# A change to a kernel

A Trainium2 kernel in Tile. Each change is traced through the code before it is run; then its result is given, and at the end why.

## The inputs

From the reference program:

~~~python
D_MODEL = 1024
BATCH = 1
SEQ = 1024
DEPTH = 1
DEC_BATCH = 1
DEC_SEQ = 64
PAST_LEN = 512
CHUNK = 64
Q_BLOCK = 128
NORM_EPS = 1e-6
SSM_D_INNER = 2 * D_MODEL
SSM_HEAD_DIM = 64
SSM_HEADS = SSM_D_INNER // SSM_HEAD_DIM
SSM_GROUPS = 4
SSM_HEADS_PER_GROUP = SSM_HEADS // SSM_GROUPS
SSM_D_STATE = 128
SSM_CONV = 4
SSM_CONV_DIM = SSM_D_INNER + 2 * SSM_GROUPS * SSM_D_STATE
DT_MIN = 1e-3
DT_MAX = 1e-1
ATT_HEADS = 8
ATT_HEAD_DIM = 64
ATT_QK_WIDTH = 2 * ATT_HEADS * ATT_HEAD_DIM
ATT_V_WIDTH = ATT_HEADS * 2 * ATT_HEAD_DIM
ROPE_THETA = 500000.0
ROT_DIM = ATT_HEAD_DIM // 4
D_FF = 2816
FFN_CONV = 3
IN_SIZES = (SSM_D_INNER, SSM_CONV_DIM, SSM_HEADS, ATT_QK_WIDTH, ATT_QK_WIDTH, ATT_V_WIDTH, D_MODEL, D_MODEL)
IN_WIDTH = sum(IN_SIZES)
kernel_name = "hybrid_ssd_diffattn_convffn_stream_step"
~~~

The reference program's inputs, by name, type and shape:

~~~text
x_prompt: float32 [1, 1024, 1024]
x_sample: float32 [1, 64, 1024]
cache_k: float32 [1, 1, 512, 16, 64]
cache_v: float32 [1, 1, 512, 8, 128]
state_ssm: float32 [1, 1, 32, 64, 128]
state_ssm_conv: float32 [1, 1, 3, 3072]
state_ffn_conv: float32 [1, 1, 2, 2816]
norm_mix_w: float32 [1, 1024]
w_in: float32 [1, 1024, 10272]
ssm_conv_w: float32 [1, 4, 3072]
ssm_conv_b: float32 [1, 3072]
ssm_dt_bias: float32 [1, 32]
ssm_a_log: float32 [1, 32]
ssm_d: float32 [1, 32]
ssm_norm_w: float32 [1, 2048]
q_norm_w: float32 [1, 64]
k_norm_w: float32 [1, 64]
lambda_q1: float32 [1, 64]
lambda_k1: float32 [1, 64]
lambda_q2: float32 [1, 64]
lambda_k2: float32 [1, 64]
subln_w: float32 [1, 128]
w_branch_ssm: float32 [1, 2048, 1024]
w_branch_attn: float32 [1, 1024, 1024]
w_out: float32 [1, 1024, 1024]
norm_ffn_w: float32 [1, 1024]
w_up: float32 [1, 1024, 5632]
ffn_conv_w: float32 [1, 3, 2816]
ffn_conv_b: float32 [1, 2816]
w_down: float32 [1, 2816, 1024]
~~~

## The kernel

This version passes the check below. Parts that the changes do not touch are left out, as marked.

~~~python
import math
from itertools import chain
from contextlib import ExitStack
import concourse.bass as bass
import concourse.tile as tile
from concourse import mybir
from concourse._compat import with_exitstack
F32 = mybir.dt.float32
R32 = mybir.dt.float32r
AF = mybir.ActivationFunctionType
ALU = mybir.AluOpType
AX = mybir.AxisListType
PSUM = bass.MemoryType.PSUM
DRAM = bass.MemoryType.DRAM
P = 128
D = 1024
KT = D // P
TP, TS = 1024, 64
T = TP + TS
# ... lines 20 to 26 stand in the diff
LAMBDA_INIT = 0.8 - 0.6 * math.exp(0.0)
NEG = -1.0e30
DFF = 2816
FT = DFF // P
NORM = (128, 256, 192, 192, 192, 128)
LN_EXP = "natural_log_exp_and_others"
DOWN = (6, 8, 8)
ORD = (0, 1, 5, 2, 3, 4, 6)
QW = T // 4
ROWS = dict(fa=4, fb=4, fu=4, fs=2, fp=3, fh=2)
# ... lines 37 to 46 left out
LEAD = 2
APART = 2
ROOTS = ((0, 1), (1, 3), (3, 6), (6, 9))
QUICK = 400
AT = 4
# ... lines 52 to 58 stand in the diff
ZR = 3
LAST = 200
FIRST = 4
ATT_STEPS = 0.45
SCAN_STEPS = 1.5
# ... lines 64 to 70 stand in the diff
N_PRM = 836
@with_exitstack
def hybrid_layer(ctx: ExitStack, tc: tile.TileContext, xT, xt, prm, cst, rope, wvd, win, wbs, wba, wout, wup, wdn,
                 ckT, cv, st0, yT, kT, v, ssm, conv, ffn):
    nc = tc.nc
    V, S, G, PE = nc.vector, nc.scalar, nc.gpsimd, nc.tensor
    act = S.activation
    load = nc.sync.dma_start
# ... lines 79 to 82 left out
    q_st, k_st = (scratch(n, [2 * D, T]) for n in ("q_st", "k_st"))
    q_r, k_r = (scratch(n, [D, T]) for n in ("q_r", "k_r"))
    c_st = scratch("c_st", [2 * D, PAST])
    p_sc = {n: scratch(f"p_{n}", [4 * P, HT]) for n in ("t3", "t1", "t4", "b22", "b12")}
    m_sc, n_sc = scratch("m_sc", [D, T]), scratch("n_sc", [D, T])
    x_sc = scratch("x_sc", [3 * D, T])
    o_sc, y_sc = scratch("o_sc", [2 * D, T]), scratch("y_sc", [3 * D, T])
    z_sc, g_sc = scratch("z_sc", [2 * D, T]), scratch("g_sc", [2 * D, T])
    a_sc = scratch("a_sc", [9, 32, P])
    r_sc = scratch("r_sc", [9, P])
    h_sc = scratch("h_sc", [DFF, T])
    t_sc = scratch("t_sc", [DFF, T])
# ... lines 95 to 101 left out
    pm = ctx.enter_context(tc.tile_pool(name="pm", bufs=2, space=PSUM))
    more, at_bank = (None, 0), 0
    def acc(w):
        nonlocal at_bank
        pool, n = more
        at_bank = (at_bank + 1) % (n + 2)
        pool, tag = (pool, "mx") if at_bank < n else (pm, "mm")
        t = pool.tile([P, 512], F32, name=tag, tag=tag)
        return t[:, :w]
    wp = tc.alloc_tile_pool(name="wp", bufs=1, side="right")
    extra, turn, ahead, quick = None, 0, AHEAD_IN, QUICK
    def weight_tiles(k, m, pool=None):
        nonlocal turn
        if pool is None:
            turn = (turn + 1) % 3
        p, b = (pool, 1) if pool is not None else (extra, 1) if extra is not None and turn == 0 else (wp, 2)
        w = p.tile([P, WMAX], F32, name="w_f", tag="w_f", bufs=b)
        hi = p.tile([P, WMAX], R32, name="w_hi", tag="w_hi", bufs=b)
        lo = p.tile([P, WMAX], R32, name="w_lo", tag="w_lo", bufs=b)
        return [t[:, : k * m].rearrange("p (k m) -> p k m", k=k) for t in (w, hi, lo)]
    def weights(block, k, m, pool=None):
        w, hi, lo = weight_tiles(k, m, pool)
        with tc.high_priority(ahead):
            load(out=w, in_=block.rearrange("p (k m) -> p k m", k=k))
            S.copy(hi, w)
            V.tensor_tensor(out=lo, in0=w, in1=hi, op=ALU.subtract)
        return hi, lo
    def product(ps, terms):
        n = len(terms)
        for i, (a_hi, a_lo, b_hi, b_lo) in enumerate(terms):
            PE.matmul(ps, a_hi, b_hi, start=i == 0, stop=False)
            PE.matmul(ps, a_hi, b_lo, start=False, stop=False)
            PE.matmul(ps, a_lo, b_hi, start=False, stop=i == n - 1)
    def product_over(ps, w_hi, w_lo, rows_of):
        product(ps, [(w_hi[:, k], w_lo[:, k], *rows_of[k]) for k in range(KT)])
    def project(block, evac):
        w_hi, w_lo = weights(block, KT, P)
        for (c, w), rows_of in zip(CH, plain):
            ps = acc(w)
# ... lines 141 to 144 left out
    def units_of(name, s, at=None):
        pool = un1 if (at or name)[0] == "b" else un2
        return [pool.tile([P, 4, W2[s]], R32, name=f"{name}{s}{x}", tag=f"{at or name}{s}{x}") for x in range(2)]
    def k_rows(parts, c, s):
        return [[t[:, k % 4] for t in parts[f"b{k // 4 + 1}{c + 1}", s]] for k in range(KT)]
    def branch(stage, side, src, wts, gates, adds, out, step=1):
        def next_to(m, c, w):
            tiles = []
            for d, r0 in ([(g_sc, gates)] if gates is not None else []) + [(d, 0) for d in adds]:
# ... lines 154 to 158 left out
        if gates is not None and not adds:
            ready = {(m, c): next_to(m, c, w) for c, w in CH[:3] for m in TURNS[0]}
        parts = []
        for i, (c, w) in enumerate(CH):
            tiles = {(f"b{h + 1}{i // 2 + 1}", i % 2): units_of(f"b{h + 1}{i // 2 + 1}", i % 2) for h in range(2)}
            parts.append(k_rows(tiles, i // 2, i % 2))
            for k in range(0, KT, step):
                if stage is None:
                    for u, t in enumerate(tiles[f"b{k // 4 + 1}{i // 2 + 1}", i % 2]):
                        load(out=t.bitcast(F32),
                             in_=src[D * u + P * k : D * u + P * (k + step), c : c + w].rearrange("(k p) t -> p k t", p=P))
                else:
# ... lines 171 to 173 left out
                    S.copy(hi, t)
# ... lines 175 to 200 left out
        for _ in gen:
# ... lines 202 to 216 left out
    xn = [[xn_pool.tile([P, KT, w], R32, name=f"xn_{u}{x}", tag=f"{u}{x}") for u in ("hi", "lo")] for x, (c, w) in enumerate(WIDE)]
    rr = tc.alloc_tile_pool(name="rr", bufs=1)
    rrow, rt = rr.tile([P, T], F32, name="rrow"), rr.tile([9, P], F32, name="rt")
# ... lines 220 to 223 left out
    def stat(w):
        t = ps1.tile([P, 512], F32, name="st", tag="st")
        return t[:, :w]
# ... lines 227 to 233 left out
        load(out=par[:, :O_CW], in_=prm[:, :O_CW])
        V.tensor_scalar_mul(par[:, :O_CW], par[:, :O_CW], -1.0)
    load(out=par[:, O_DTB:O_AL], in_=prm[:, O_DTB:O_AL])
    def plain_rows():
        c = 0
        for x, w in enumerate(NORM):
            xc = nx.tile([P, KT, max(NORM)], F32, name="xc", tag="xc", bufs=4)
# ... lines 241 to 244 left out
            for k in range(KT):
                hi, lo = (t[:, k, c % 384 : c % 384 + w] for t in xn[c // 384])
                act(hi, xc[:, k, :w], AF.Copy, scale=col(O_MIX + k))
                V.scalar_tensor_tensor(lo, xc[:, k, :w], col(O_MIX + k), hi, ALU.mult, ALU.subtract)
# ... lines 249 to 253 left out
    def token_roots():
        V.memset(rtok, 1.0)
        for a, b in ROOTS:
            for i in range(a, b):
                n = min(P, T - i * P)
                t = nx.tile([P, D], F32, name="xt", tag="xt", bufs=9)
                load(out=t[:n], in_=xt[P * i : P * i + n, :])
                act(t[:n], t[:n], AF.Square, accum_out=rtok[:n, i : i + 1])
            rstd_of(nx, rtok[:, a:b], rtok[:, a:b], b - a, "nt", 1.0 / D, 9)
# ... lines 263 to 265 left out
    def values(f, w2, dt=None):
        m = 256 if dt is None else 272
        for i in range(9):
            n = min(P, T - i * P)
            ps = acc(m)[:n]
            hi, lo = (t[:, :, P * (i % 3) : P * (i % 3) + n] for t in xn[i // 3])
            product(ps, [(hi[:, k], lo[:, k], *w2[k]) for k in range(KT)])
            vo = staged("vo")[:, :256]
            with tc.high_priority(quick or ahead):
                act(vo[:n], ps[:, :256], AF.Copy, scale=rtok[:n, i : i + 1])
                if dt is not None:
# ... lines 277 to 283 left out
    with tc.high_priority(QUICK):
        for u, by in enumerate((1, 2)):
# ... lines 286 to 288 left out
        for u, by in enumerate((1, 2)):
            w, hi, lo = w2[u]
            for k in range(0, 4, by):
                for _ in range(by):
                    next(more_rows)
                S.copy(hi[:, k : k + by], w[:, k : k + by])
                V.tensor_tensor(out=lo[:, k : k + by], in0=w[:, k : k + by], in1=hi[:, k : k + by], op=ALU.subtract)
# ... lines 296 to 304 left out
    for _ in range(LEAD):
        next(two[0])
    two.append(values(1, by_k([weights(wvd[2 + u], 4, 272, p) for u, p in enumerate((extra, first))]), dtw))
# ... lines 308 to 310 left out
    for i in range(8):
        for u in two:
            next(u, None)
        if i == 3:
# ... lines 315 to 317 left out
            for a, b, by in ((O_SN, O_SN + 4 * ZS, -1.0), (O_SN + 4 * ZS, O_D, -0.5), (O_QN, O_FW, -1.0)):
# ... lines 319 to 324 left out
    more = s1.enter_context(tc.tile_pool(name="psx", bufs=5, space=PSUM)), 5
# ... lines 326 to 330 left out
    un1 = tc.alloc_tile_pool(name="xq", bufs=1, side="right")
# ... lines 332 to 334 left out
    ps = stat(P)
    PE.matmul(ps[:9], rtok, ident, start=True, stop=True)
    S.copy(rt, ps[:9])
    load(out=r_sc, in_=rt)
    load(out=rrow, in_=r_sc.rearrange("a b -> (a b)")[:T].unsqueeze(0).to_broadcast([P, T]))
    w2 = [weights(win[B_V + u], 4, 256) for u in range(2)]
    third = values(2, by_k(w2))
    places = units_of("b22", 0), units_of("b22", 1)
# ... lines 343 to 359 stand in the diff
        S.copy(hi, src)
        V.tensor_tensor(out=lo, in0=src, in1=hi, op=ALU.subtract)
    def cols(s):
        return slice(O2[s], O2[s] + W2[s])
# ... lines 364 to 368 left out
    def raw_row(name):
        return raw.tile([P, T], F32, name=name, tag="raw", bufs=RAW)
    def rooted(k):
        x = [raw_row("xr") for _ in range(2)]
# ... lines 373 to 377 left out
        (b11, b12), (b21, b22), (t1, t2), (t3, t4) = ((y[:, :HT], y[:, HT:]) for y in (*x, t, u))
        def put(n, src):
            for s in range(2):
                split(*(y[:, k] for y in parts[n, s]), src[:, cols(s)])
        put("b11", b11)
        V.tensor_tensor(out=t1, in0=b12, in1=b11, op=ALU.subtract)
        put("b21", b21)
        yield
        V.tensor_tensor(out=t2, in0=b22, in1=t1, op=ALU.subtract)
        V.tensor_tensor(out=t3, in0=b22, in1=b12, op=ALU.subtract)
        V.tensor_tensor(out=t4, in0=b21, in1=t2, op=ALU.subtract)
        put("t2", t2)
# ... lines 390 to 392 left out
    def steps():
        four = [raw_row(n) for n in ("da", "af")]
        da, e, t = (four[0][:, 288 * i : 288 * (i + 1)].rearrange("p (a b) -> p a b", b=32) for i in range(3))
        tail = raw_row("dt2")
        t2 = tail[:, :288].rearrange("p (a b) -> p a b", b=32)
        u = dtw
        act(e, u, AF.Abs)
        act(e, e, AF.Exp, scale=-1.0)
        V.tensor_scalar_add(t, e, 2.0)
        V.reciprocal(t, t)
        V.tensor_tensor(out=t, in0=t, in1=e, op=ALU.mult)
        V.tensor_tensor(out=t2, in0=t, in1=t, op=ALU.mult)
        V.tensor_scalar(e, t2, 1.0 / 17, None, ALU.mult)
        for n in (15, 13, 11, 9, 7, 5, 3):
            V.scalar_tensor_tensor(e, e, 1.0 / n, t2, ALU.add, ALU.mult)
        V.scalar_tensor_tensor(e, e, 1.0, t, ALU.add, ALU.mult)
        V.tensor_scalar_max(u, u, 0.0)
        V.scalar_tensor_tensor(dt_tok, e, 2.0, u, ALU.mult, ALU.add)
        an = tail[:, 288:320]
        act(an, par[:, O_AL : O_AL + 32], AF.Exp)
# ... lines 413 to 422 stand in the diff
        act(dtw, dtw, AF.Exp)
# ... lines 424 to 430 stand in the diff
            V.tensor_copy(af[:, c : c + w], pf[:32, :w])
# ... lines 432 to 441 stand in the diff
    raw.release()
    st.release()
    rr.release()
    xn_pool.release()
    un2 = tc.alloc_tile_pool(name="xd", bufs=1)
    rows_l = tc.alloc_tile_pool(name="rl", bufs=1)
# ... lines 448 to 455 stand in the diff
    def left_parts(blocks, early=None, by=G, order=(0, 1, 2, 3)):
        a = []
        for src in blocks:
            w = wp.tile([P, WMAX], F32, name="w_f", tag="w_f", bufs=2)
            n = src.shape[1] // 2
            load(out=w[:, : 2 * n], in_=src)
            a += [w[:, :n], w[:, n : 2 * n]]
        q11, q12, q21, q22 = a
        s1, s2 = (row("fs", x)[:, :n] for x in ("ws1", "ws2"))
        by.tensor_tensor(out=s1, in0=q21, in1=q22, op=ALU.add)
# ... lines 466 to 472 stand in the diff
            t = [wp.tile([P, WMAX], R32, name=x, tag=x, bufs=2) for x in ("w_hi", "w_lo")]
            for i, src in enumerate((s1, q22)):
                hi, lo = (x[:, 512 * i : 512 * i + n] for x in t)
                split(hi, lo, src)
                yield 4 + i, (hi, lo)
        if early is not None:
# ... lines 479 to 481 left out
        for p in order:
            if p == 4:
                yield from shared()
            elif early is None or p > 2:
                if p == 3:
                    by.tensor_tensor(out=q21, in0=q11, in1=q21, op=ALU.subtract)
                yield p, own((q11, s2, q12, q21)[p])
        if 4 not in order:
            yield from shared()
        by.tensor_tensor(out=s2, in0=q12, in1=s2, op=ALU.subtract)
        hi, lo = (wp.tile([P, WMAX], R32, name=x, tag=x, bufs=2)[:, :n] for x in ("w_hi", "w_lo"))
        split(hi, lo, s2)
        yield 6, (hi, lo)
    def more_left(f):
        x = next(coming, None)
        if x is not None:
# ... lines 498 to 503 stand in the diff
    def plain_left(n):
        hi, lo = weights(blocks_of(n)[0], KT, P)
        return [t.rearrange("p k m -> p (k m)") for t in (hi, lo)]
    def in_parts(n, early=None):
        return left_parts(blocks_of(n), early, V if n < 2 else G)
    def load_part(n, at=None):
        for s in range(2):
            hi, lo = parts[n, s] = units_of(n, s, at)
            load(out=lo.bitcast(F32), in_=p_sc[n].rearrange("(k p) t -> p k t", p=P)[:, :, cols(s)])
            split(hi, lo, lo.bitcast(F32))
    def in_pair(n):
        kind, j = INPUT[n]
        u1, u2 = (row("fu", x) for x in ("u1", "u2"))
        banks, out = {}, {}
        def pile(key, p, s, start):
            if start:
                banks[key, s] = acc(W2[s])
            ps, w, b = banks[key, s], left[n][p], parts[PARTS[p], s]
            for k in range(4):
                c = slice(P * k, P * (k + 1))
                for i, (x, y) in enumerate(((0, 0), (0, 1), (1, 0))):
                    PE.matmul(ps, w[x][:, c], b[y][:, k], start=start and k == i == 0, stop=k == 3 and i == 2,
                              skip_group_check=not start)
            return ps
        def to(r, c, s):
            if (r, c) not in out:
                out[r, c] = row("fp", "pre")
            a, w = O2[s], W2[s]
# ... lines 532 to 535 left out
            m = TP - HT - a
            return [(out[r, c][:, 3 + a : 3 + a + m], slice(0, m)), (out[r, c][:, 6 + a + m : 6 + a + w], slice(m, w))]
        def conv(r, c):
            f, pre, m = 2 * j + r, out[r, c], TP - HT
            n = HT if c == 0 else HT + 3
            if c == 0:
                G.memset(pre[:, 0:3], 0.0)
            else:
                G.tensor_copy(pre[:, 0:3], out[r, 0][:, HT : HT + 3])
                G.tensor_copy(pre[:, m + 3 : m + 6], par[:, O_CS + 3 * f : O_CS + 3 * f + 3])
                G.tensor_copy(conv_o[:, f, 0:3], pre[:, m : m + 3])
                G.tensor_copy(conv_o[:, f, 3:6], pre[:, HT + 3 : HT + 6])
            cw = lambda i: col(O_CW + 4 * f + i)
            cc = row("fc", "cc")
# ... lines 550 to 553 left out
            if c == 0:
                load(out=x_sc[P * f : P * (f + 1), :HT], in_=cc[:, :HT])
            else:
                load(out=x_sc[P * f : P * (f + 1), HT:TP], in_=cc[:, :m])
                load(out=x_sc[P * f : P * (f + 1), TP:], in_=cc[:, m + 3 : HT + 3])
        def done(r, c):
            cs = slice(HT * c, HT * (c + 1))
# ... lines 561 to 567 left out
            t = out[r, c][:, :HT]
# ... lines 569 to 571 left out
            else:
                if kind not in squares:
                    squares[kind] = row("ss", "ss")
                ss = squares[kind][:, cs]
                if (kind, c) not in begun_squares:
                    begun_squares.add((kind, c))
                    act(ss, t, AF.Square)
                else:
                    sq = row("fc", "sq")[:, :HT]
                    act(sq, t, AF.Square)
                    V.tensor_tensor(out=ss, in0=ss, in1=sq, op=ALU.add)
            load(out={"z": z_sc, "q": q_r, "k": k_r}[kind][P * f : P * (f + 1), cs], in_=t)
        at = yield
        for _ in range(14):
            p, s = at
            us = cols(s)
# ... lines 588 to 596 stand in the diff
                ps = pile(key, p, s, start)
                for dst, x in to(r, c, s):
# ... lines 599 to 616 stand in the diff
            rows_at = lambda y, r0: y[r0 + P * j : r0 + P * (j + n), c : c + w].rearrange("(j p) t -> p j t", p=P)
            if keep is not None:
                load(out=rows_at(keep, 0), in_=x)
            lo = x.bitcast(R32)
# ... lines 621 to 656 stand in the diff
        return u
    early = [plain_left(0), plain_left(1)]
    for n in ("t3", "t1", "t4", "b22"):
        load_part(n)
    left = {}
    coming = in_parts(0, early[0])
    for _ in range(7):
# ... lines 664 to 679 left out
    for n in range(1, len(INPUT)):
        coming = in_parts(n + 1) if n + 1 < len(INPUT) else iter(())
        u = pairs[1] if n == 1 else begun_in(n)
        for at, (p, s) in enumerate(rest if n == 1 else [(p, s) for p in range(7) for s in range(2)]):
# ... lines 684 to 693 left out
        if n in (3, 7):
            beside = chain(beside, finishing("q" if n == 3 else "k"))
    run(beside)
    plain = [k_rows(parts, c, s) for c in range(2) for s in range(2)]
    rows_r.release()
    rows_l.release()
    un2.release()
# ... lines 701 to 707 stand in the diff
                gt = staged("gt")[:, :w]
                if j < KT:
                    S.copy(gt, ps)
                else:
                    act(gt, ps, AF.Tanh, scale=0.5)
                seen["stored"] = load(out=g_sc[P * j : P * (j + 1), c : c + w], in_=gt)
            yield from project(win[B_G + j], evac)
    def z_tiles(tiles):
        for j in tiles:
            def evac(ps, c, w):
                zr = staged("zr")[:, :w]
                seen["tanh"] = act(zr, ps, AF.Tanh, scale=0.5)
                V.scalar_tensor_tensor(zr, zr, 1.0, ps, ALU.add, ALU.mult)
                seen["stored"] = load(out=z_sc[P * j : P * (j + 1), c : c + w], in_=zr)
            yield from project(win[B_Z + j], evac)
    def stream():
        for kind, which in ORDER:
            if kind == "g" and which[0] < KT:
                with tc.issue_after(seen["tanh"].ins):
                    S.preload_act_table_set(LN_EXP)
            yield from {"z": z_tiles, "g": gate_tiles}[kind](which)
        two = [gate_tiles([j]) for j in (1, 0)]
        for _ in CH:
# ... lines 731 to 733 left out
    def fill(rate):
        nonlocal spare
        spare += rate
        while spare > 0:
            w = next(filler, None)
            if w is None:
                break
            spare -= w / UNIT
    with (tc.tile_pool(name="ak", bufs=1) as ak, tc.tile_pool(name="at", bufs=1) as at,
          tc.tile_pool(name="psc", bufs=1, space=PSUM) as psc, tc.tile_pool(name="psa", bufs=1, space=PSUM) as pa):
        def head_tiles(h):
            def fetch(name, n, b, parts):
                t = ak.tile([P, n], R32, name=name, tag=name, bufs=b)
# ... lines 747 to 750 left out
            q, k, ck = by_head(q_st), by_head(k_st), by_head(c_st)
            q_t, kh_t, kl_t, ch_t, cl_t = [[None] * 2 for _ in range(5)]
            sides = ((0, 512), (512, T))
            q_src = lambda c: [(0, q[0])] if c == 0 else [(0, q[1][64:128]), (64, q[1][0:64])]
            twice = lambda src, u: [(0, src[64 * u : 64 * u + 64]), (64, src[64 * u : 64 * u + 64])]
            def component(c, x):
                a, b = sides[x]
                for to, name, parts in ((q_t, "q", q_src(c)), (kh_t, "kh", twice(k[c], 0)), (kl_t, "kl", twice(k[c], 1))):
                    to[c] = to[c] or [None] * 2
                    to[c][x] = fetch(f"{name}_{x}", b - a, 3, [(lo, src[:, a:b]) for lo, src in parts])
            def past(u, to, name):
                for c in range(2):
                    to[c] = fetch(name, PAST, 2, twice(ck[c], u))
            v_t = ak.tile([P, 9, P], F32, name="v_t", tag="v_t", bufs=2)
            cv_t = ak.tile([P, 4, P], F32, name="cv_t", tag="cv_t", bufs=1)
            def values_of():
                load(out=v_t[:, :8], in_=v[0:TP, P * h : P * (h + 1)].rearrange("(a p) e -> p a e", p=P))
                load(out=v_t[:TS, 8], in_=v[TP:T, P * h : P * (h + 1)])
# ... lines 769 to 785 left out
        def attend(h, i, tiles, o_t, ssq, s0):
            q_t, kh_t, kl_t, ch_t, cl_t, v_t, cv_t = tiles
            n = min(P, T - i * P)
            nk = P * (i + 1) if i < 8 else PAST + TS
            sm = at.tile([P, 2], F32, name="sm", tag="sm", bufs=4)
            mx = at.tile([P, 2], F32, name="mx", tag="mx", bufs=4)
            both = None
            sc = []
            for c in range(2):
                if nk <= 512:
                    if both is None:
# ... lines 797 to 801 left out
                for a in range(0, nk, 512):
                    b = min(512, nk - a)
                    if i < 8:
                        r_hi, r_lo = kh_t[c][a // 512][:, :b], kl_t[c][a // 512][:, :b]
                    elif a == 0:
                        r_hi, r_lo = ch_t[c], cl_t[c]
                    else:
# ... lines 809 to 815 stand in the diff
                    V.tensor_reduce(out=mx[:n, c : c + 1], in_=ps[:n, :nk], axis=AX.X, op=ALU.max, negate=True)
            if both is not None:
                b3 = both.rearrange("p (c k) -> p c k", c=2)
                V.memset(b3[0:64, :, nk - 64 : nk], NEG)
                V.tensor_reduce(out=mx[:n], in_=b3[:n, :, :nk], axis=AX.X, op=ALU.max, negate=True)
            pr = []
            for c in range(2):
                p_t = at.tile([P, 1024], F32, name="p_t", tag="p_t", bufs=PROBS)
                dst = s0[:n, i : i + 1] if c == 0 else sm[:n, 0:1]
                act(p_t[:n, :nk], sc[c][:n, :nk], AF.Exp, bias=mx[:n, c : c + 1], accum_out=dst)
# ... lines 826 to 832 left out
            for b0 in range(0, nb, 4):
                pt = pa.tile([P, 512], F32, name="pt", tag="pt", bufs=2)
# ... lines 835 to 837 left out
                for b in range(b0, min(nb, b0 + 4)):
                    kw = min(P, nk - b * P)
                    PE.transpose(pt[:kw, (b - b0) * P : (b - b0) * P + n], pr[1][:n, b * P : b * P + kw], ident[:n, :n])
                    full += kw == P
                m3 = lambda x, k: x.rearrange("p (a b) -> p a b", b=P)[:, :k, :n]
                if full:
                    if (i + b0 // 4) % 2:
                        S.copy(m3(a4, full), m3(pt, full))
# ... lines 846 to 849 left out
            po = pa.tile([P, 512], F32, name="po", tag="pt", bufs=2)
            for b in range(nb):
# ... lines 852 to 858 left out
                PE.matmul(po[:n, :P], a_t[b // 4][:kw, b % 4 * P : b % 4 * P + n], rhs, start=b == 0, stop=b == nb - 1)
            S.copy(o_t[:n, i], po[:n, :P])
            act(po[:n, P : 2 * P], po[:n, :P], AF.Square, accum_out=ssq[:n, i : i + 1])
            yield
        def head_out(h, o_t, ssq, s0):
            ms, rs, t0, t1 = (at.tile([P, 9], F32, name=n, tag=n, bufs=2) for n in ("ms", "ors", "on0", "on1"))
# ... lines 865 to 872 left out
            V.scalar_tensor_tensor(rs, t1, 1.5, t0, ALU.add, ALU.mult)
            for b0 in range(0, 9, 4):
                pt = pa.tile([P, 512], F32, name="pt2", tag="pt", bufs=2)
                top = min(9, b0 + 4)
                for i in range(b0, top):
                    n = min(P, T - i * P)
                    V.scalar_tensor_tensor(o_t[:n, i], o_t[:n, i], rs[:n, i : i + 1], wsub[:n], ALU.mult, ALU.mult)
                    PE.transpose(pt[:, (i - b0) * P : (i - b0) * P + n], o_t[:n, i], ident[:n, :n])
                w = min(T, top * P) - b0 * P
                hi, lo = (at.tile([P, 512], R32, name=n, tag="a_t", bufs=AT)[:, :w] for n in ("oh", "ol"))
                S.copy(hi, pt[:, :w])
                V.tensor_tensor(out=lo, in0=pt[:, :w], in1=hi, op=ALU.subtract)
                for u, t in enumerate((hi, lo)):
                    load(out=o_sc[D * u + P * h : D * u + P * (h + 1), b0 * P : b0 * P + w], in_=t.bitcast(F32))
        fill(FIRST)
        later = []
        tiles = head_tiles(0)
        with tc.issue_after(seen["stored"].ins):
# ... lines 891 to 901 left out
        V.tensor_tensor(out=nlam, in0=lam[:, 1:2], in1=lam[:, 0:1], op=ALU.subtract)
        V.tensor_scalar_add(nlam, nlam, -LAMBDA_INIT)
        waiting = []
        def settle(n):
            while len(waiting) > n:
                unit, done = waiting.pop(0)
                run(unit)
                if done is not None:
                    late.append(done)
        late = []
        for h in range(8):
            if h == 1:
                with tc.issue_after(seen["row"].ins):
# ... lines 915 to 922 left out
            for x, i in enumerate(ATT_ORDER):
                unit = attend(h, i, tiles, o_t, ssq, s0)
                next(unit)
                while late:
                    late.pop(0)()
                done = None
                if i == ATT_ORDER[-1]:
# ... lines 930 to 936 stand in the diff
        for f in late:
            f()
    with (tc.tile_pool(name="sin", bufs=1) as sin, tc.tile_pool(name="sp", bufs=1) as sp,
          tc.tile_pool(name="psi", bufs=1, space=PSUM) as psi, tc.tile_pool(name="pss", bufs=1, space=PSUM) as pss):
        more = psi, 1
# ... lines 942 to 951 left out
        def ask(i, g, c, w, o):
# ... lines 953 to 955 left out
            load(out=bc[:, :, :L], in_=a_sc[ch, h8, :L].unsqueeze(0).to_broadcast([P, 8, L]))
            return bc
        def front(g, ch, o, bx, xs, bc):
# ... lines 959 to 966 left out
            for j in range(4):
                PE.transpose(tr[:L, P * j : P * (j + 1)], xs[:, j, cs], ident)
            cb = psi.tile([P, 512], F32, name="cb", tag="cb")
            PE.transpose(cb[:L, 0:P], bx[:, 0, cs], ident)
            PE.matmul(cb[:L, P : P + L], bx[:, 0, cs], bx[:, 1, cs], start=True, stop=True)
            b_cb = sp.tile([P, 2 * P], F32, name="b_cb", tag="b_cb", bufs=3)
            S.copy(b_cb[:L, : P + L], cb[:L, : P + L])
            xx = sp.tile([P, 2, 8, 64], F32, name="xx", tag="xx", bufs=2)
            xdt, xw = xx[:, 0], xx[:, 1]
            tr3 = tr[:L].rearrange("p (e q) -> p e q", e=8).unsqueeze(1).to_broadcast([L, 2, 8, 64])
            V.tensor_tensor(out=xx[:L], in0=tr3, in1=dtt[:L, :, ch, h8].unsqueeze(3).to_broadcast([L, 2, 8, 64]), op=ALU.mult)
# ... lines 978 to 980 left out
            V.tensor_tensor(out=bc[:L, :, :L], in0=bc[:L, :, :L], in1=b_cb[:L, P : P + L].unsqueeze(1).to_broadcast([L, 8, L]), op=ALU.mult)
            return L, cs, bc, e2, b_cb, xdt, xw
        def back(g, ch, bx, y, state, start, L, cs, bc, e2, b_cb, xdt, xw):
            h8 = slice(8 * g, 8 * g + 8)
            yi = psi.tile([P, 4, P], F32, name="yi", tag="yi")
            for e in range(8):
                u = 64 * (e % 2)
                PE.matmul(yi[u : u + 64, e // 2, :L], xdt[:L, e], bc[:L, e, :L], start=True, stop=True)
            if ch == 8:
                state = start
            if state is not None:
                ye = pss.tile([P, 4, P], F32, name="ye", tag="ye")
                for j in range(4):
                    PE.matmul(ye[:, j, :L], state[:, P * j : P * (j + 1)], bx[:, 1, cs], start=True, stop=True)
                V.tensor_tensor(out=y[:, :, cs], in0=ye[:, :, :L], in1=e2[:, :, :L], op=ALU.mult)
                V.tensor_tensor(out=y[:, :, cs], in0=y[:, :, cs], in1=yi[:, :, :L], op=ALU.add)
            else:
                S.copy(y[:, :, cs], yi[:, :, :L])
            up = pss.tile([P, 512], F32, name="stp", tag="stp")
            PE.matmul(up, b_cb[:L, :P], xw[:L].rearrange("p e q -> p (e q)"), start=True, stop=True)
            new = sp.tile([P, 512], F32, name="state", tag="state", bufs=2)
            if state is None:
                S.copy(new, up)
            else:
                G.tensor_tensor(out=new.rearrange("p (e q) -> p e q", e=8), in0=state.rearrange("p (e q) -> p e q", e=8),
                                in1=decs[:, ch, h8].unsqueeze(2).to_broadcast([P, 8, 64]), op=ALU.mult)
# ... lines 1007 to 1017 left out
        def normed(g, c, w, xs, zt, y):
            ps = psi.tile([P, 512], F32, name="gst", tag="cb")[:, :w]
            PE.matmul(ps, ones, zt[:, 0], start=True, stop=True)
            rs = sp.tile([P, 384], F32, name="grs", tag="grs", bufs=2)[:, :w]
            with tc.high_priority(ahead):
                S.copy(rs, ps)
            rstd_of(sp, rs, rs, w, "gn", (1.0 if g < ZS else 0.25) / 512)
            return rs
        def scaled(g, c, w, xs, zt, y, rs):
            for j in range(4):
                V.scalar_tensor_tensor(y[:, j], y[:, j], col(O_SN + 4 * g + j), rs, ALU.mult, ALU.mult)
            if g >= 2:
                r0 = D * 2 + 4 * P * (g - 2)
                load(out=y_sc[r0 : r0 + 4 * P, c : c + w].rearrange("(j p) t -> p j t", p=P), in_=y)
                return
            hi, lo = zt.bitcast(R32), y.bitcast(R32)
            for j in (0, 2):
                js = slice(j, j + 2)
                S.copy(hi[:, js], y[:, js])
                V.tensor_tensor(out=lo[:, js], in0=y[:, js], in1=hi[:, js], op=ALU.subtract)
            for u, t in enumerate((zt, y)):
                r0 = D * u + 4 * P * g
                load(out=y_sc[r0 : r0 + 4 * P, c : c + w].rearrange("(j p) t -> p j t", p=P), in_=t)
        ends = []
        def scan():
            spans = [(g, c, w) for g in range(4) for c, w in WIDE]
            steps = [(i, g, c, w, o) for i, (g, c, w) in enumerate(spans) for o in range(0, w, P)]
            got, due = [fetch(*x) for x in spans[:2]], None
# ... lines 1046 to 1055 left out
            for n, (i, g, c, w, o) in enumerate(steps):
                now, coming = coming, begin(n + 1)
# ... lines 1058 to 1069 left out
                if o == 1 * P and due is not None:
                    rs = normed(*due)
# ... lines 1072 to 1075 left out
                if c + o + P >= min(c + w, T):
                    due = g, c, w, xs, gates[i], y[:, :, :w]
# ... lines 1078 to 1103 left out
        load(out=conv, in_=conv_o)
# ... lines 1105 to 1132 left out
    def row(tag, name, dt=F32):
        w = {"fa": 4 * QW, "fb": 4 * QW + 8, "fp": 2 * QW + 4}.get(tag, 2 * QW)
        return rows.tile([P, w], dt, name=name, tag=tag, bufs=ROWS[tag])
# ... lines 1136 to 1140 left out
        w = wp.tile([P, WMAX], F32, name="w_f", tag="w_f", bufs=2)[:, :1024]
        hi, lo = (unit(*u).rearrange("p a t -> p (a t)")[:, :1024] for u in home[at])
# ... lines 1143 to 1152 left out
        w_hi, w_lo = kept[m]
# ... lines 1154 to 1174 left out
    def norm(q):
        ps = psf.tile([P, 512], F32, name="st2", tag="st2")[:, :QW]
# ... lines 1177 to 1179 left out
        rs = t[1][:, :QW]
# ... lines 1181 to 1186 left out
        hi, lo = B[name, s] = [unit(*at) for at in home[name, s]]
# ... lines 1188 to 1191 left out
        V.tensor_tensor(out=b11, in0=b12, in1=b11, op=ALU.subtract)
        V.tensor_tensor(out=t2, in0=b22, in1=b11, op=ALU.subtract)
        part("t2", s, t2)
        yield
        V.tensor_tensor(out=b12, in0=b22, in1=b12, op=ALU.subtract)
# ... lines 1197 to 1200 left out
        V.tensor_tensor(out=b21, in0=b21, in1=t2, op=ALU.subtract)
# ... lines 1202 to 1219 left out
        for _ in range(2):
# ... lines 1221 to 1224 left out
    third, fourth, firsts = norm(2), norm(3), differences(0)
# ... lines 1226 to 1242 left out
    def pair(f):
        pre = [row("fp", "pre") for _ in range(2)]
        hb = [row("fh", "hb") for _ in range(2)]
        u1, u2 = (couple(row("fu", n)) for n in ("u1", "u2"))
# ... lines 1247 to 1250 left out
        def pile(key, p, s, start):
            if start:
                banks[key, s] = acc(QW)
            ps, w, b = banks[key, s], left[f][p], B[PARTS[p], s]
            for k in range(4):
                c = slice(P * k, P * (k + 1))
                for i, (x, y) in enumerate(((0, 0), (0, 1), (1, 0))):
                    PE.matmul(ps, w[x][:, c], b[y][:, k], start=start and k == i == 0, stop=k == 3 and i == 2,
                              skip_group_check=not start)
            return ps
# ... lines 1261 to 1269 left out
        def put(h, cc):
            for o, d, n in ((0, 0, 544),) if h == 0 else ((0, 0, 480), (480, 482, 64)):
                G.tensor_tensor(out=hb[h][:, o : o + n], in0=hb[h][:, o : o + n], in1=cc[:, d : d + n], op=ALU.mult)
            load(out=h_sc[P * f : P * (f + 1), 544 * h : 544 * (h + 1)], in_=hb[h][:, :544])
        at = yield
        for _ in range(14):
# ... lines 1276 to 1313 left out
    for _ in range(2):
# ... lines 1315 to 1327 left out
        V.tensor_tensor(out=b11, in0=b12, in1=b11, op=ALU.subtract)
        V.tensor_tensor(out=b12, in0=b22, in1=b12, op=ALU.subtract)
        V.tensor_tensor(out=b22, in0=b22, in1=b11, op=ALU.subtract)
        V.tensor_tensor(out=b21, in0=b21, in1=b22, op=ALU.subtract)
# ... lines 1332 to 1334 left out
    parts, held, spare = {}, {}, []
# ... lines 1336 to 1339 left out
        hi, lo = [unit(*x) if at is not None else couple(row("fb", "ph", R32), 4) for x in at or (0, 1)]
        hi, lo = hi[:, :n], lo[:, :n]
        raw = lo.bitcast(F32)
        load(out=raw, in_=d[r : r + P * n, QW * (2 * c + s) : QW * (2 * c + s + 1)].rearrange("(k p) t -> p k t", p=P))
        split(hi, lo, raw)
        parts[g, s, p] = hi, lo
        held[s, p] = at
    def right_parts(g, order):
        old = dict(held) if g else {(s, p): home[PARTS[p], s] for s in range(2) for p in range(7)}
        coming = [(s, p) for s in range(2) for p in ORD]
        places = [x for x in spare]
        spare.clear()
        for _ in range(len(places)):
# ... lines 1353 to 1365 left out
    def down_pair(i):
        g, m = divmod(i, 4)
        n, apart, end = DOWN[g] // 2, i % 4 in (0, 3), i + 1 == 4 * len(DOWN)
        u1, u2 = (row("fu", "u")[:, : 2 * QW] for _ in range(2))
# ... lines 1370 to 1414 left out
                V.tensor_tensor(out=quadrant(5, "fp")[:, qs], in0=banks["d", s], in1=u1[:, qs], op=ALU.add)
# ... lines 1416 to 1423 left out
    for f in range(1, FT):
        coming = up_parts(f + 1) if f + 1 < FT else down_parts(0)
        u = pairs[1] if f == 1 else begun(f)
        steps = [(p, s) for p in range(7) for s in range(2)]
        if f == 1:
            steps = [(p, s) for p in (1, 3, 4, 5, 6) for s in range(2)]
        elif f + 1 == FT:
            steps = [(p, s) for s in range(2) for p in range(7)]
# ... lines 1432 to 1447 left out
    load(out=ffn, in_=ffn_o)
    spare.append(None)
    for i in range(4 * len(DOWN)):
# ... lines 1451 to 1454 left out
        steps = [(p, s) for p in range(7) for s in range(2)] if i % 4 in (1, 2) else [(p, s) for s in range(2) for p in ORD]
# ... lines 1456 to 1471 left out
def pack(inputs):
# ... lines 1473 to 1514 left out
    rope = np.stack([tab(np.cos), tab(np.sin)], 1)
# ... lines 1516 to 1558 left out
~~~

## The check

Each version is built for the chip and then run in the instruction-level simulator with its race detector on. The run must end, and the outputs must be finite and agree with the reference within bounds. A version can fail by a data race, a semaphore race, a deadlock, NaN or inf, wrong values, a read of memory that it has not written, or a refusal by the build. The simulator fills memory that was never written with NaN and refuses most reads of bytes that still belong to an earlier tile. Tile gives a tile its slot at its first write; tiles of one tag take their slots in the order in which the code first writes them, while other ready work may be reordered; a deadlock over slots is found when the kernel is built. The race detector takes semaphore waits and drains, with what follows from them, as order. Queue order serves between TensorE's matmuls and transposes, except in the row-tile case below; on another engine it does not order a compute instruction's write after an earlier compute instruction's read, whatever the distance. It also counts as data races, when nothing orders them, two engines on one PSUM bank and 32-partition quadrant, reads included; two matmuls from different row tiles of one tiling mode into one bank and quadrant; and two Pool instructions in which different Q7 cores both read or both write the same 16 partitions, the cores being counted from each operand's start partition. A wait on an engine's compute instruction covers its earlier compute instructions. Most reads of SBUF or PSUM bytes last written under another tensor's name are refused, padding included.

## Change 1, to the kernel above

~~~diff
--- before.py
+++ after.py
@@ -20,7 +20,7 @@
 PAST = 512
 WIDE = ((0, 384), (384, 384), (768, 320))
 HT = T // 2
-W2, O2 = (384, 160), (0, 384)
+W2, O2 = (272, 272), (0, 272)
 CH = tuple((HT * c + O2[s], W2[s]) for c in range(2) for s in range(2))
 UNIT = 363.0
 EPS = 1e-6
@@ -52,7 +52,7 @@
 DEEP = 2
 PROBS = 5
 RAW = 6
-IN_ROWS = dict(fs=2, fu=3, fp=4, fc=3, ss=2)
+IN_ROWS = dict(fs=2, fu=2, fp=4, fc=3, fx=2, ss=2)
 ZS = 3
 AHEAD_IN = 100
 AHEAD = 100
@@ -64,7 +64,7 @@
 BRANCH_AT = 4
 ORDER = (("g", (15, 14)), ("z", range(4 * ZS, 16)), ("g", range(13, 7, -1)), ("g", range(7, 1, -1)))
 INPUT = ([(k, i) for k in "qk" for i in range(4)]
-         + [x for i in range(2 * ZS) for x in (("c", 2 * i), ("c", 2 * i + 1), ("z", i))])
+         + [("z", i) for i in range(ZS)] + [x for i in range(ZS) for x in (*(("c", 4 * i + j) for j in range(4)), ("z", ZS + i))])
 O_MIX, O_FFN, O_CW, O_CB, O_SN, O_D = 0, 8, 16, 112, 136, 152
 O_QN, O_KN, O_FW, O_FB, O_CS = 168, 176, 184, 250, 272
 O_FS, O_DTB, O_AL, O_SUB, O_LAM = 344, 388, 420, 452, 580
@@ -343,17 +343,12 @@
     w3 = []
     for u in range(2):
         w = wp.tile([P, WMAX], F32, name="w_f", tag="w_f", bufs=2)[:, :1024]
-        hi_lo = [t.rearrange("p a t -> p (a t)") for t in places[0]]
-        pieces = [(0, 1024, [t[:, :1024] for t in hi_lo])]
-        if u == 1:
-            pieces = [(0, 512, [t[:, 1024:1536] for t in hi_lo]),
-                      (512, 1024, [t.rearrange("p a t -> p (a t)")[:, :512] for t in places[1]])]
+        hi, lo = (t.rearrange("p a t -> p (a t)")[:, :1024] for t in places[u])
         with tc.high_priority(ahead):
             load(out=w, in_=win[B_V + 2 + u])
-            for a, b, (hi, lo) in pieces:
-                S.copy(hi, w[:, a:b])
-                V.tensor_tensor(out=lo, in0=w[:, a:b], in1=hi, op=ALU.subtract)
-                w3 += [[t[:, 256 * k : 256 * (k + 1)] for t in (hi, lo)] for k in range((b - a) // 256)]
+            S.copy(hi, w)
+            V.tensor_tensor(out=lo, in0=w, in1=hi, op=ALU.subtract)
+        w3 += [[t[:, 256 * k : 256 * (k + 1)] for t in (hi, lo)] for k in range(4)]
     fourth = values(3, w3)
     parts = {}
     def split(hi, lo, src):
@@ -413,10 +408,10 @@
         V.scalar_tensor_tensor(da, dt_tok, -1.0, an.unsqueeze(1).to_broadcast([P, 9, 32]), ALU.mult, ALU.mult)
         V.memset(da[TS:, 8, :], 0.0)
         flat = lambda x: x.rearrange("p a b -> p (a b)")
-        pa = stat(288)
+        pa = acc(288)
         PE.matmul(pa, tri, flat(da), start=True, stop=True)
         V.tensor_scalar(flat(nacum), pa, -1.0, None, ALU.mult)
-        pl = stat(288)
+        pl = acc(288)
         PE.matmul(pl, ones, flat(da), start=True, stop=True)
         act(flat(decs), pl, AF.Exp)
         V.tensor_tensor(out=flat(dtw), in0=pl, in1=flat(nacum), op=ALU.add)
@@ -424,7 +419,7 @@
         V.tensor_tensor(out=dtw, in0=dtw, in1=dt_tok, op=ALU.mult)
         af = four[1][:32]
         for c, w in WIDE:
-            pf = stat(512)
+            pf = acc(512)
             for i in range(c // P, -(-(c + w) // P)):
                 n = min(P, T - i * P)
                 PE.matmul(pf[:32, i * P - c : i * P - c + n], da[:n, i], tri[:n, :n], start=True, stop=True)
@@ -432,10 +427,11 @@
         load(out=a_sc[:8].rearrange("c h t -> h c t"), in_=af[:, :TP].rearrange("h (c t) -> h c t", t=P))
         load(out=a_sc[8, :, :TS], in_=af[:, TP:T])
     making = chain(*(rooted(k) for k in range(4)))
-    for u in chain(third, fourth):
+    for i, u in enumerate(chain(third, fourth)):
         next(making, None)
+        if i == 9:
+            steps()
     run(making)
-    steps()
     wq8 = cp.tile([P, 8], F32, name="wq8")
     V.tensor_scalar_mul(wq8, par[:, O_QN : O_QN + 8], 0.125)
     ahead = AHEAD
@@ -448,8 +444,8 @@
     rows_r = tc.alloc_tile_pool(name="rg", bufs=1, side="right")
     def row(tag, name, dt=F32):
         if tag == "fa":
-            return rows_l.tile([P, T], dt, name=name, tag=tag, bufs=4)
-        w = {"fp": HT + 6, "fc": HT + 6, "ss": T}.get(tag, HT)
+            return rows_l.tile([P, KT * P], dt, name=name, tag=tag, bufs=4)
+        w = {"fp": HT + 6, "fc": HT + 3, "ss": T, "fs": 4 * P}.get(tag, HT)
         return rows_r.tile([P, w], dt, name=name, tag=tag, bufs=IN_ROWS[tag])
     def couple(t, n=2):
         return t[:, : n * QW].rearrange("p (a t) -> p a t", a=n)
@@ -466,7 +462,7 @@
         by.tensor_tensor(out=s2, in0=s1, in1=q11, op=ALU.subtract)
         def own(src):
             t = row("fa", "wh", R32)
-            hi, lo = t[:, :n], t[:, 544 : 544 + n]
+            hi, lo = t[:, :n], t[:, 4 * P : 4 * P + n]
             split(hi, lo, src)
             return hi, lo
         def shared():
@@ -498,6 +494,7 @@
             left.setdefault(f, {})[x[0]] = x[1]
     FIRST_BLOCK = dict(q=B_Q, k=B_K, c=B_X, z=B_Z)
     squares, begun_squares = {}, set()
+    seen = {}
     def blocks_of(n):
         kind, j = INPUT[n]
         return [win[FIRST_BLOCK[kind] + 2 * j + r] for r in range(2)]
@@ -588,9 +585,9 @@
             if p == 0:
                 S.copy(u1[:, us], pile("a", p, s, True))
             elif p == 1:
-                V.tensor_tensor(out=u2[:, us], in0=pile("b", p, s, True), in1=u1[:, us], op=ALU.add)
+                seen["read"] = V.tensor_tensor(out=u2[:, us], in0=pile("b", p, s, True), in1=u1[:, us], op=ALU.add)
             elif p == 3:
-                V.tensor_tensor(out=u1[:, us], in0=pile("b", p, s, False), in1=u1[:, us], op=ALU.add)
+                seen["read"] = V.tensor_tensor(out=u1[:, us], in0=pile("b", p, s, False), in1=u1[:, us], op=ALU.add)
             else:
                 r, c, key, start, u = {2: (0, 0, "a", False, None), 4: (1, 1, "c", True, u1), 5: (1, 0, "d", True, u1),
                                        6: (0, 1, "c", False, u2)}[p]
@@ -599,18 +596,31 @@
                     if u is None:
                         S.copy(dst, ps[:, x])
                     else:
-                        V.tensor_tensor(out=dst, in0=ps[:, x], in1=u[:, us][:, x], op=ALU.add)
+                        seen["read"] = V.tensor_tensor(out=dst, in0=ps[:, x], in1=u[:, us][:, x], op=ALU.add)
                 if s == 1:
                     done(r, c)
             at = yield
+    def in_turn(items):
+        due = None
+        for prepare, finish in items:
+            now, due = due, (finish, prepare())
+            if now is not None:
+                with tc.issue_after(seen["read"].ins):
+                    now[0](*now[1])
+            yield
+        with tc.issue_after(seen["read"].ins):
+            due[0](*due[1])
+        yield
     def finishing(kind):
         d, to, keep, wcol = {"q": (q_r, q_st, None, lambda j: wq8[:, j : j + 1]),
                              "k": (k_r, k_st, kT, lambda j: col(O_KN + j))}[kind]
+        yield
+        yield
         rs = squares[kind]
         for c, w in WIDE:
             ps = stat(w)
             PE.matmul(ps, blk, rs[:, c : c + w], start=True, stop=True)
-            t = [row("fp", "n1") for _ in range(2)]
+            t = [row("fx", "n1") for _ in range(2)]
             rstd_of(None, rs[:, c : c + w], ps, w, "qn", 1.0 / 64, t=t)
             yield
         def put(x, hi, j, n, c, w):
@@ -621,36 +631,49 @@
             split(hi, lo, x)
             for u, y in enumerate((hi, lo)):
                 load(out=rows_at(to, D * u), in_=y.bitcast(F32))
-        for j in range(2, KT):
-            for c in (0, HT):
-                x = row("fp", "x")[:, :HT]
+        def part_of(j, c):
+            def prepare():
+                x = row("fx", "x")
                 load(out=x, in_=d[P * j : P * (j + 1), c : c + HT])
+                return x,
+            def finish(x):
                 V.scalar_tensor_tensor(x, x, wcol(j), rs[:, c : c + HT], ALU.mult, ALU.mult)
                 put(x.unsqueeze(1), row("fc", "xh", R32)[:, :HT].unsqueeze(1), j, 1, c, HT)
-                yield
+            return prepare, finish
+        def turned(c):
+            def prepare():
+                x, cosine = couple(row("fx", "x")), couple(row("fc", "rp"))
+                load(out=x, in_=d[0 : 2 * P, c : c + QW].rearrange("(j p) t -> p j t", p=P))
+                load(out=cosine, in_=rope[:, :, c : c + QW])
+                return x, cosine
+            def finish(x, cosine):
+                for j in range(2):
+                    V.scalar_tensor_tensor(x[:, j], x[:, j], wcol(j), rs[:, c : c + QW], ALU.mult, ALU.mult)
+                co, si = (cosine[:, i].unsqueeze(1).to_broadcast([P, 2, QW]) for i in range(2))
+                t = row("fc", "rt")
+                y = couple(t)
+                V.tensor_tensor(out=y, in0=x, in1=si, op=ALU.mult)
+                V.tensor_tensor(out=x, in0=x, in1=co, op=ALU.mult)
+                V.tensor_tensor(out=x[:, 0], in0=x[:, 0], in1=y[:, 1], op=ALU.subtract)
+                V.tensor_tensor(out=x[:, 1], in0=x[:, 1], in1=y[:, 0], op=ALU.add)
+                put(x, couple(t.bitcast(R32)), 0, 2, c, QW)
+            return prepare, finish
+        yield from in_turn([part_of(j, c) for j in range(2, KT) for c in (0, HT)])
         for c in range(0, T, QW):
-            x, cosine, t = couple(row("fp", "x")), couple(row("fc", "rp")), couple(row("fc", "xh", R32))
-            load(out=x, in_=d[0 : 2 * P, c : c + QW].rearrange("(j p) t -> p j t", p=P))
-            load(out=cosine, in_=rope[:, :, c : c + QW])
-            yield
-            for j in range(2):
-                V.scalar_tensor_tensor(x[:, j], x[:, j], wcol(j), rs[:, c : c + QW], ALU.mult, ALU.mult)
-            co, si = (cosine[:, i].unsqueeze(1).to_broadcast([P, 2, QW]) for i in range(2))
-            y = couple(row("fc", "rt"))
-            V.tensor_tensor(out=y, in0=x, in1=si, op=ALU.mult)
-            V.tensor_tensor(out=x, in0=x, in1=co, op=ALU.mult)
-            V.tensor_tensor(out=x[:, 0], in0=x[:, 0], in1=y[:, 1], op=ALU.subtract)
-            V.tensor_tensor(out=x[:, 1], in0=x[:, 1], in1=y[:, 0], op=ALU.add)
-            put(x, t, 0, 2, c, QW)
-            yield
+            yield from in_turn([turned(c)])
     def cached_keys():
-        for j in range(KT):
-            x, hi = (row("fp", "x")[:, :PAST], row("fc", "xh", R32)[:, :PAST])
-            load(out=x, in_=ckT[P * j : P * (j + 1), :])
-            split(hi, x.bitcast(R32), x)
-            for u, y in enumerate((hi, x)):
-                load(out=c_st[D * u + P * j : D * u + P * (j + 1), :], in_=y.bitcast(F32))
-            yield
+        def part_of(j):
+            def prepare():
+                x = row("fx", "x")[:, :PAST]
+                load(out=x, in_=ckT[P * j : P * (j + 1), :])
+                return x,
+            def finish(x):
+                hi = row("fc", "xh", R32)[:, :PAST]
+                split(hi, x.bitcast(R32), x)
+                for u, y in enumerate((hi, x)):
+                    load(out=c_st[D * u + P * j : D * u + P * (j + 1), :], in_=y.bitcast(F32))
+            return prepare, finish
+        yield from in_turn([part_of(j) for j in range(KT)])
     def begun_in(n):
         u = in_pair(n)
         next(u)
@@ -701,7 +724,6 @@
     st = tc.alloc_tile_pool(name="st", bufs=1, side="right")
     s1.close()
     more = None, 0
-    seen = {}
     def gate_tiles(tiles):
         for j in tiles:
             def evac(ps, c, w):
@@ -809,7 +831,7 @@
                         r_hi, r_lo = kh_t[c][1][:, TP - 512 :], kl_t[c][1][:, TP - 512 :]
                     lhs = q_t[c][i // 4 > 0][:, P * i - 512 * (i > 3) : P * i - 512 * (i > 3) + n]
                     PE.matmul(ps[:n, a : a + b], lhs, r_hi, start=True, stop=False)
-                    PE.matmul(ps[:n, a : a + b], lhs, r_lo, start=False, stop=True)
+                    seen["scores"] = PE.matmul(ps[:n, a : a + b], lhs, r_lo, start=False, stop=True)
                 if both is None:
                     if i < 8:
                         V.memset(ps[0:64, nk - 64 : nk], NEG)
@@ -930,7 +952,8 @@
                     done = lambda h=h, o=o_t, q=ssq, s=s0: head_out(h, o, q, s)
                 waiting.append((unit, done))
                 settle(DEEP)
-                fill(ATT_STEPS)
+                with tc.issue_after(seen["scores"].ins):
+                    fill(ATT_STEPS)
                 if h == 0 and x < 3:
                     seen["row"] = seen["stored"]
         settle(0)
~~~

### Trace

1. The diff, hunk by hunk.
 - `W2, O2`: split 384/160 becomes 272/272; touches `CH`, the `units_of` tiles, `cols` and matmul widths.
 - `IN_ROWS`: tag `fu` goes from 3 slots to 2; a new tag `fx` gets 2.
 - `INPUT`: reorders the c and z pairs.
 - `w3`: two value blocks go into `places[0]` and `places[1]`.
 - `steps`: `pa`, `pl` and `pf` move from `stat` (tag `st`) to `acc`; `steps()` runs at i == 9.
 - `row`: `fa` 1088 to 1024, `fc` 550 to 547, `fs` 544 to 512 elements; `own` puts lo at 512.
 - `seen` is created earlier; three reads of `pile` are recorded as `seen["read"]`.
 - `in_turn`, `finishing`, `cached_keys`: rows move to `fx`, loads go one item ahead, Vector work follows `seen["read"]`.
 - Attention: `fill` is traced under `issue_after(seen["scores"].ins)`.

2. Does the 272 split stay in bounds? A pair of parts was 4*(384+160)*4 = 8704 bytes per copy and is now 4*(272+272)*4 = 8704. `CH` is (0,272), (272,272), (544,272), (816,272), covering 1088. In `to` for c = 1 and s = 1, a = 272 and m = 1024-544-272 = 208: the first slice is 275:483, the second is 486:550, and the row is 550 wide. For s = 0 the span 0:272 lies below the 480 boundary; its handling stands in left-out lines. One matmul writes 272 fp32 columns, inside a bank. The printed indices close.

3. `places[u]` flattens to 4*272 = 1088 elements, and 1024 are used. Each u appends four 256-column pairs, so `w3` has eight, as `product` over KT = 8 needs. The later `load_part("b22")` takes the same tags after release. Closed.

4. Are the narrowed rows wide enough? `conv` at c = 1 uses up to HT+3 = 547 of `fc`. `own` uses 512+512 = 1024 of `fa`. `fs` is sliced to n = 512. All fit. On the right, rows change by -2176 (`fu`), +4352 (`fx`), -256 (`fs`) and -36 (`fc`) bytes; the left pool loses 1024. Net growth is under 1 KiB, and the total cannot be formed from the printed lines.

5. `steps()` mid-way: `rooted` may hold about four `raw` rows, and `steps` first writes `da`, then `dt2`, then `af`. A seventh row must wait for a `rooted` row or for `dt2`. Could that lock? The printed part of `rooted` after its yield still first writes one row, `xt3`, but the code does so ahead of the rows of `steps`, and it reads nothing that `steps` makes, so it can drain. `pf` waits in its bank for `af`, and the printed `rooted` lines use no PSUM. No cycle shows; the left-out lines 373 to 377 and 390 to 392 are not judged.

6. `acc(288)` and `acc(512)` return slices of a [128, 512] F32 tile, one 2 KiB bank. Each is written by PE and read by Vector or Scalar under Tile's dependencies. Legal.

7. `INPUT` still has 8 + 3 + 15 = 26 entries, with c 0..11 and z 0..5 each once. `n in (3, 7)` still follows the last q and the last k. `finishing` reads `squares[kind]` after two yields, when the named kind's pairs have been traced. Closed.

8. Can `in_turn` starve tag `fx`? Trip 0 prepares x0; trip 1 prepares x1 and finishes x0; trip 2 prepares x2 in x0's slot and finishes x1. Two are live and two exist. `turned` runs one item per call: one `fx`, `rp` and `rt` of `fc`. Writing hi over y in `t` comes after the last read of y and Tile orders it. `seen["read"]` is traced earlier and needs no `fx` or `fc` row, so the edge points backwards in the trace. Closed.

9. `seen["scores"]` is a PE matmul traced before `fill`, so the new edges bind only later PE instructions to an earlier one. `waiting` is settled before `fill`. No printed line makes the scores wait for the fill that is traced after them. Closed.

10. What does `fu` = 2 carry? `u1, u2 = (row("fu", x) for x in ("u1", "u2"))` are per pair. Slots are taken at first write: u1 at p = 0 (`S.copy(u1[:, us], ...)`), u2 at p = 1 (`V.tensor_tensor(out=u2[:, us], ...)`). u1 is read at p = 1, rewritten at p = 3 and read at p = 4 and 5; u2 is read at p = 6. One pair alone needs both slots until p = 5.
 From n = 2 on, pairs run one after another: the next u1 waits for the previous p = 5, which needs no new `fu` row. That closes for n >= 2.

11. Do pairs 0 and 1 overlap? `early = [plain_left(0), plain_left(1)]` prepares the first block of both; it holds q11 and q12, the operands of p = 0 and p = 2. Pair 1 is then taken from `pairs[1]` with steps `rest` rather than all fourteen, so some steps of pair 1 were traced before the loop reaches n = 1. The later feed-forward twin spells its remainder as `(1, 3, 4, 5, 6)`, leaving p = 0 and p = 2 as the early ones; there `fu` has 4 slots. Lines 664 to 679, which hold the input order, are left out.

12. With that order the first writes of tag `fu` are: pair 0 u1, pair 1 u1, pair 0 u2, pair 1 u2. Three slots serve it: the third write has a slot, and pair 1 u2 waits for pair 0. With two:
 - slot 0: pair 0 u1, held to its p = 5;
 - slot 1: pair 1 u1, held to its p = 5;
 - pair 0 u2 waits for either.
 Pair 0 p = 3 accumulates into bank `b`, which p = 1 must first read into u2, and p = 3 rewrites u1. So pair 0 u1 is not released without u2. Pair 1 u1 needs pair 1 u2, which is first written after pair 0 u2. Neither slot comes free.

13. Could the early order avoid it? If pair 0 did p = 1 before pair 1's p = 0, slots 0 and 1 would be pair 0's and pair 1 would only wait. The name `rest` and the two plain blocks made together speak for both pairs doing p = 0 and 2 first, but the unseen lines decide.

14. Ranking: the slot cycle on `fu` would be met first, when the kernel is built, and on every schedule, because the first-write order of a tag is fixed. No other hunk shows a fault in the printed lines. Should the left-out order put pair 0's p = 1 first, the riskiest new access would be `prepare()` ahead of `finish`, closed by the two `fx` slots. The forecast is a deadlock over slots, held with moderate confidence.

Verdict before the run: it deadlocks (chance of passing: 42 in 100).

### Result

The version deadlocked.

~~~text
DeadlockException: Deadlock detected!
Tile b1201_8547 (needed by I-8548, InstDMACopy from kernel.py::509) is waiting for a slot of tag 'b1201' (without tag= or offset=, a tile's tag is its name) of pool 'xq' (bufs=1); all of that tag's slots are held by t201_925.
Tile b1211_8552 (needed by I-8553, InstDMACopy from kernel.py::509) is waiting for a slot of tag 'b1211' (without tag= or offset=, a tile's tag is its name) of pool 'xq' (bufs=1); all of that tag's slots are held by t211_927.
Tile x_2078 (needed by I-2079, InstDMACopy from kernel.py::668) is waiting for a slot of tag 'fx' of pool 'rg' (bufs=2); all of that tag's slots are held by x_2000, x_2040.
Tile u2_1691 (needed by I-1824, InstTensorTensor from kernel.py::588) is waiting for a slot of tag 'fu' of pool 'rg' (bufs=2); all of that tag's slots are held by u1_1690, u1_1692.
Tile mm_2106 (needed by I-2107, InstMatmult from kernel.py::522) is waiting for a slot of tag 'mm' (without tag= or offset=, a tile's tag is its name) of pool 'pm' (bufs=2); all of that tag's slots are held by mm_1891, mm_1907.
Tile mx_2002 (needed by I-2003, InstMatmult from kernel.py::522) is waiting for a slot of tag 'mx' (without tag= or offset=, a tile's tag is its name) of pool 'psx' (bufs=5); all of that tag's slots are held by mx_1811, mx_1825, mx_1876, mx_1922, mx_1986.
Tile w_hi_1982 (needed by I-1984, InstTensorCopy from kernel.py::355) is waiting for a slot of tag 'w_hi' (without tag= or offset=, a tile's tag is its name) of pool 'wp' (bufs=2); all of that tag's slots are held by w_hi_1686, w_hi_1975.
Tile w_f_2236 (needed by I-2237, InstDMACopy from kernel.py::457) is waiting for a slot of tag 'w_f' (without tag= or offset=, a tile's tag is its name) of pool 'wp' (bufs=2); all of that tag's slots are held by w_f_2016, w_f_2018.
Tile ws2_2021 (needed by I-2023, InstTensorTensor from kernel.py::462) is waiting for a slot of tag 'fs' of pool 'rg' (bufs=2); all of that tag's slots are held by ws1_2020, ws2_1844.
[cut]
~~~

## Trying a fix

Step 12 found it: `u2_1691`, needed by I-1824 at line 588, waits on `fu`, whose two slots hold `u1_1690` and `u1_1692`. The repair must give pair 1's early `u1` another slot; `fx` rows are equally wide, so no space is added.

~~~diff
--- before.py
+++ after.py
@@ -511,5 +511,5 @@
     def in_pair(n):
         kind, j = INPUT[n]
-        u1, u2 = (row("fu", x) for x in ("u1", "u2"))
+        u1, u2 = row("fx" if n == 1 else "fu", "u1"), row("fu", "u2")
         banks, out = {}, {}
         def pile(key, p, s, start):
~~~

Pair 0 then owns both `fu` slots, and pair 1's `u2` only waits for pair 0. Pair 1's `u1` holds one `fx` slot until its p = 5, so prepared key rows share the other: each load waits for the previous row's `finish`, which needs no later row. No space is added. A second fault, in space or order, may still be hidden in left-out lines. Chance of passing: 77 in 100.

The patched version passed the check.

The run confirms that the patch cures the build's slot cycle and that the change passes the simulator; the patched version was not run on a chip. `fu=2` and two `fx` slots stay. While pair 1's `u1` holds its `fx` slot, what likely gives way is the one-item-ahead load in `cached_keys`. The run tests all hunks together, so none is proven alone. The try says that the repair must move pair 1's `u1`; that is too strict, since giving pair 0's `u2` a slot outside `fu` would break the same cycle.

## Why change 1 failed

Tile gives a slot at first write and keeps the first writes of one tag in the code's order, so an interleaved pair of generators needs some holder that can finish without a later tile of that tag. `IN_ROWS` in the change set `fu=2` and left no such holder. The kernel before the change had `fu=3`, which gave pair 0 both of its rows beside pair 1's early one.

On a chip. The build stops while the instructions are being ordered, so no program exists and nothing reaches a chip.

The trace in hindsight. The forecast of the trace was right, and step 12 decided it. Its order rested on left-out lines, as steps 11 and 13 say; the tiles that hold `fu` in the message settle that doubt.

Step 8's count of two live rows holds inside `in_turn`: `now, due = due, (finish, prepare())` runs before `now[0](*now[1])`, so x2 is prepared before x1 is finished, with x0 finished one trip earlier. The full `fx` in the message is likely a consequence of the `fu` cycle, since the patched version adds a user to `fx` and passes.

Step 9 says that `waiting` is settled before `fill`. `settle(DEEP)` with `DEEP = 2` leaves up to two units waiting, which did not change the outcome.

To carry over. When a change cuts a tag's slot count, list the tag's first writes in traced order across generators that are interleaved, and check, at each first write that finds no free slot, that some holder can finish without that tile or a later one of the same tag, directly or through other waits.
